# A change to a kernel

A Trainium2 kernel in raw Bass. Each change is traced through the code before it is run; then its result is given, and at the end why.

## The inputs

From the reference program:

~~~python
D_MODEL = 2048
BATCH = 1
SEQ = 256
DEPTH = 1
F32 = jnp.float32
CHUNK = 64
N_META = 16
N_MIXERS = 3
CONV_WIDTH = 31
MLA_HEADS = D_MODEL // 128
MLA_Q_LORA = D_MODEL // 4
MLA_KV_LORA = D_MODEL // 8
MLA_NOPE = 128
MLA_ROPE = 64
MLA_V = 128
ROPE_THETA = 10000.0
Q_BLOCK = 128
HGRN_HEAD_DIM = 128
HGRN_HEADS = D_MODEL // HGRN_HEAD_DIM
HGRN_BLOCK = 16
N_EXPERTS = 32
N_GROUPS = 4
EXPERTS_PER_GROUP = N_EXPERTS // N_GROUPS
TOP_K = 2
EXPERT_FF = D_MODEL // 4
MOE_BLOCK = 256
DEEPNORM_ALPHA = (2 * DEPTH) ** 0.25
DEEPNORM_BETA = (8 * DEPTH) ** -0.25
N_CONV_LAYERS = len(range(0, DEPTH, N_MIXERS))
N_MLA_LAYERS = len(range(1, DEPTH, N_MIXERS))
N_HGRN_LAYERS = len(range(2, DEPTH, N_MIXERS))
LN_EPS = 1e-5
RMS_EPS = 1e-6
kernel_name = 'hybrid_chunk_causal_conv_mla_hgrn2_moe'
~~~

The reference program's inputs, by name, type and shape:

~~~text
x: float32 [1, 256, 2048]
meta_tokens: float32 [16, 2048]
ln_mix_g: float32 [1, 2048]
ln_mix_b: float32 [1, 2048]
ln_ffn_g: float32 [1, 2048]
ln_ffn_b: float32 [1, 2048]
conv_pw1_w: float32 [1, 2048, 4096]
conv_pw1_b: float32 [1, 4096]
conv_dw_w: float32 [1, 31, 2048]
conv_dw_b: float32 [1, 2048]
conv_ln_g: float32 [1, 2048]
conv_ln_b: float32 [1, 2048]
conv_pw2_w: float32 [1, 2048, 2048]
conv_pw2_b: float32 [1, 2048]
mla_wdq: float32 [0, 2048, 512]
mla_q_norm_g: float32 [0, 512]
mla_wuq: float32 [0, 512, 3072]
mla_wdkv: float32 [0, 2048, 320]
mla_kv_norm_g: float32 [0, 256]
mla_wukv: float32 [0, 256, 4096]
mla_wo: float32 [0, 2048, 2048]
hgrn_w_in: float32 [0, 2048, 8192]
hgrn_lb_logits: float32 [1, 2048]
hgrn_norm_g: float32 [0, 128]
hgrn_wo: float32 [0, 2048, 2048]
router_w: float32 [2048, 32]
router_b: float32 [32]
moe_w_gate: float32 [1, 32, 2048, 512]
moe_w_up: float32 [1, 32, 2048, 512]
moe_w_down: float32 [1, 32, 512, 2048]
~~~

## The kernel

This version passes the check below. Parts that the changes do not touch are left out, as marked.

~~~python
import concourse.bass as bass
from concourse import mybir
from concourse.bass import ds
from contextlib import ExitStack
D = 2048
SEQ = 256
META = 16
LEN = META + SEQ
TAPS = 31
E = 32
GROUPS = 4
PER = E // GROUPS
FF = 512
P = 128
KT = D // P
TT = SEQ // P
SLOTS = 64
# ... lines 18 to 22 left out
RING = 12
# ... lines 24 to 27 left out
QUAD = 4
QUADS = E // QUAD
# ... lines 30 to 36 left out
PIECES = (4, 2)
# ... lines 38 to 40 left out
PAIR_OF = (0, 1, 2, 1)
# ... lines 42 to 44 left out
SQUARED = ((4, 8), (8, 12), (12, 14), (14, 15), (0, 4), (15, 16))
NORMED = ((0, 1), (1, 2), (2, 4), (4, 8), (8, 12), (12, 16))
def build(nc, xT_in, x_in, par_in, w1, w2, b2, ln1_g, ln1_b, ln2_g, ln2_b, rw_in, rb_in, wg, wu, wd, out):
# ... lines 48 to 51 left out
    with ctx:
        def sb(name, shape, dt=f32):
            return ctx.enter_context(nc.sbuf_tensor(name, shape, dt))
        def sem(name):
            return ctx.enter_context(nc.semaphore(name))
# ... lines 57 to 62 left out
        ring_xT = sb("ring", [P, RING * 2048 + KT * LEN])
        ring = ring_xT[:, 0:(RING + 2) * 2048].rearrange("p (s n) -> p s n", n=2048)
# ... lines 65 to 77 left out
        gain, bias = (conv[:, 8 * a:8 * a + 8, :].rearrange("p k t -> p (k t)") for a in range(2))
# ... lines 79 to 90 left out
        ones = sb("ones", [P, P])
        mean_w = sb("mean_w", [P, P])
        ident = sb("ident", [P, P])
# ... lines 94 to 100 stand in the diff
        logit_parts = glu_sig[:, 0, 0:SEQ]
        norm_tmp = glu_sig[:, 1, 0:TT]
        rb = sb("rb", [P, E])
        stats = sb("stats", [P, TT, 4, 6])
# ... lines 105 to 130 left out
        h_hi = terms_r[:, 0:16, :].rearrange("p (t b) (a n) -> p t (b a) n", t=TT, a=2)
        h_lo = gain_bias_r[:, :, :].rearrange("p t (k n) -> p t k n", n=P)
        def by_k(t, g):
            return h[:, t, g * 1024:(g + 1) * 1024].rearrange("p (n c) -> p c n", c=8)
        xgT = conv[:, :, :].rearrange("p k (i s) -> p k i s", i=QUAD)
# ... lines 136 to 141 left out
        result = ring[:, 0:TT, :]
        wd_end = wd.rearrange("e (f p) n -> e p f n", p=P)
        ps = ctx.enter_context(nc.psum_tensor("ps", [P, 8, 512], f32))
# ... lines 145 to 156 left out
        gfirst = ps[:, 7, small + 2 * TT * GROUPS:small + 2 * TT * GROUPS + TT]
        best_f = ps[:, 7, small + 32:small + 32 + 2 * TT].rearrange("p (t k) -> p t k", t=TT)
        ps_shift, ps_mean, ps_var = ps[:, 5, 0:SEQ], ps[:, 5, 0:SEQ], ps[:, 4, 0:SEQ]
# ... lines 160 to 171 stand in the diff
        w_first_in = [[sem(f"w{c}_piece{q}") for q in range(PIECES[c] - 1)] for c in range(2)]
        w_first_hi, w_first_lo = ([sem(f"{n}{c}_pieces") for c in range(2)] for n in ("w_hi", "w_lo"))
        par_s, x_s, b2_s, gain_s, bias_s, rw_s, rb_s = (
# ... lines 175 to 191 left out
        ones_r_s = sem("ones_r_s")
# ... lines 193 to 209 left out
        rows_ps = sem("rows_ps")
# ... lines 211 to 214 left out
        h_hi_s, h_lo_s = sem("h_hi"), sem("h_lo")
# ... lines 216 to 226 left out
        pT_sb = sem("pT_sb")
        x_ps = sem("x_ps")
        x_sb = sem("x_sb")
        add_ps = sem("add_ps")
        added = sem("added")
# ... lines 232 to 234 left out
        midT_sb = sem("midT_sb")
        y_sb = [sem("y_sb_act"), sem("y_sb_dve")]
        end_ps = sem("end_ps")
# ... lines 238 to 244 stand in the diff
        block = ctx.enter_context(nc.Block())
        def wait(eng, s, value):
            if isinstance(value, int) and value <= 0:
                return
            eng.wait_ge(s, value)
        w1_v = w1.rearrange("(p k) n -> p k n", k=KT)
        DVE_LOWS = (1,)
        def piece(c, q):
            size = KT // PIECES[c]
            return slice(q * size, (q + 1) * size)
# ... lines 255 to 261 left out
        def low_made(eng, n):
            if isinstance(n, int) and n <= max(DVE_LOWS):
# ... lines 264 to 275 left out
        wg_v = wg.rearrange("e (g p c) n -> e g p (c n)", g=2, c=8)
        wu_v = wu.rearrange("e (g p c) n -> e g p (c n)", g=2, c=8)
        wd_v = wd.rearrange("e (f p c) n -> e f p (c n)", p=P, c=2)
        LOADS = [("gate", 0, 0), ("up", 0, 2), ("gate", 1, 4), ("up", 1, 6), ("down", 0, 8), ("down", 1, 10)]
        def landed_before(s):
            return W_CHUNKS // RAW if s < RAW else 0
        def chunk_used(eng, s, items):
            if not (isinstance(items, int) and items <= 0):
# ... lines 284 to 295 stand in the diff
        def expert_of(m):
            return m % E
        def block_of(m):
# ... lines 299 to 312 left out
        def _(sp):
            def first_pieces(c, col, xT_v):
                for q in range(PIECES[c]):
# ... lines 316 to 318 left out
                    landed = w_first_in[c][q] if q < PIECES[c] - 1 else arrived[raw_slot(c)]
                    sp.dma_start(by_rows(ring[:, raw_slot(c), :])[:, ks, :], w1_v[:, ks, ds(col, P)]
                                 ).then_inc(landed, 16)
            def pw1_chunks(i, xT_v=None):
                for c in range(8):
# ... lines 324 to 329 left out
                    sp.dma_start(ring[:, raw_slot(c), :].rearrange("p (k n) -> p k n", k=KT),
                                 w1_v[:, :, ds(col, P)]).then_inc(arrived[raw_slot(c)], 16)
# ... lines 332 to 334 left out
            def pw2_chunk(k):
                n = W1_CHUNKS + k
                low_made(sp, n - RAW)
                sp.dma_start(ring[:, raw_slot(n), :], w2[k * P:(k + 1) * P, :]).then_inc(arrived[raw_slot(n)], 16)
# ... lines 339 to 345 left out
            for dst, src in ((gain_k, ln1_g), (bias_k, ln1_b)):
                sp.dma_start(dst[:, :].rearrange("p (g c) -> p g c", g=2),
                             src.rearrange("o (g p c) -> p (o g) c", g=2, c=8)).then_inc(cols_s, 16)
# ... lines 349 to 361 left out
            for w, at in enumerate(ROWS_AT):
                for part in range(2):
                    for g in range(2):
                        sp.dma_start(rows_r[at + part:at + part + 1, g * 1024:(g + 1) * 1024].bitcast(f32)
# ... lines 366 to 372 stand in the diff
                            sp.wait_ge(freed[last_use(kind, s)], n)
# ... lines 374 to 405 stand in the diff
                        sp.wait_ge(w_used, W_CHUNKS - PARTS + (s - RAW) // 2 + 1)
                    elif (kind, a) == ("up", 0):
                        sp.wait_ge(first_used, n + 1)
# ... lines 409 to 417 stand in the diff
            last = load_last(sp)
            with sp.Fori(1, MID_QUAD) as i:
                quad(i)
            with sp.If(quads > QUADS):
                with sp.Fori(MID_QUAD, late) as i:
                    quad(i)
# ... lines 424 to 430 stand in the diff
            for t, c in ((1, 0), (1, 1), (1, 2), (0, 0), (1, 3), (0, 1), (0, 2), (0, 3)):
                cols = slice(c * 512, (c + 1) * 512)
                sp.wait_ge((out_dve, out_pool)[t], c + 1)
                sp.dma_start(out[t * P:(t + 1) * P, cols], result[:, t, cols]).then_inc(out_s, 16)
            sp.wait_ge(out_s, 16 * 8)
        @block.gpsimd
        def _(pool):
            n_marks = [0]
            def mark(ins):
                n_marks[0] += 1
                ins.then_inc(marks, 1)
                pool.wait_ge(marks, n_marks[0])
            def const(ins):
                ins.then_inc(consts, 1)
            mark(nc.gpsimd.memset(minus_half[:, :], -0.5))
            const(nc.gpsimd.memset(ones[:, :], 1.0))
            const(nc.gpsimd.memset(ones_b[:, :], 1.0))
            const(nc.gpsimd.memset(mean_w[:, :], 1.0 / D))
            mark(nc.gpsimd.memset(ident[:, :], 0.0))
            const(nc.gpsimd.affine_select(out=ident[:, :], in_=ident[:, :], compare_op=ALU.not_equal, fill=1.0,
# ... lines 451 to 466 left out
            def pool_sum(tile, j):
                part = products_of(j)
                last = isinstance(tile, int) and tile == KT - 1
# ... lines 470 to 473 left out
                nc.gpsimd.tensor_tensor(part[:, 0, :], part[:, 0, :], part[:, 1, :], ALU.add
                                        ).then_inc(pool_steps if last else pooled, 1)
# ... lines 476 to 520 left out
            for n in range(4):
                t, g = n % 2, n // 2
                part = slice(8 * g, 8 * g + 8)
# ... lines 524 to 529 stand in the diff
                cols = slice(c * 512, (c + 1) * 512)
                pool.wait_ge(scaled_r, c + 1)
                nc.gpsimd.tensor_tensor(result[:, 1, cols], result[:, 1, cols], bias[:, cols], ALU.add
                                        ).then_inc(out_pool, 1)
        @block.scalar
        def _(act):
            def preload(func):
                act.preload_act_table(func)
            def high(n, c):
                act.wait_ge(arrived[raw_slot(c)], 16 * (n - c) // RAW + 16 * (c // RAW) + 16)
                wait(act, w_used, n - PARTS + 1)
                nc.scalar.activation(ring_r[:, hi_slot(c), :], ring[:, raw_slot(c), :], ACT.Copy
                                     ).then_inc(w_hi, 1)
            preload(ACT.Sigmoid)
            for c in range(2):
                for q in range(PIECES[c]):
                    ks, last = piece(c, q), q == PIECES[c] - 1
                    if c == 0:
                        act.wait_ge(xT_in_s[q], 16)
                        nc.scalar.activation(x_hi[:, ks, :], xT[:, ks, :], ACT.Copy).then_inc(x_hi_s, 1)
                    act.wait_ge(arrived[raw_slot(c)] if last else w_first_in[c][q], 16)
                    nc.scalar.activation(by_rows(ring_r[:, hi_slot(c), :])[:, ks, :],
                                         by_rows(ring[:, raw_slot(c), :])[:, ks, :], ACT.Copy
                                         ).then_inc(w_hi if last else w_first_hi[c], 1)
# ... lines 554 to 556 left out
            nc.scalar.activation(b2_parts[:, 0, :], b2_cols[:, :], ACT.Copy).then_inc(b2_hi, 1)
            act.wait_ge(par_s, 16)
            def gates_of(i):
                for j in range(4):
                    tile = 4 * i + j
                    last = isinstance(tile, int) and tile == KT - 1
                    at = tile * PAR
                    first = isinstance(tile, int) and tile == 0
                    def gate():
                        act.wait_ge(w_used, 2 * tile + 2)
                        wait(act, made, tile - 1)
                        nc.scalar.activation(glu_sig[:, j % 2, :], ps[:, 2 * PAIR_OF[j] + 1, 0:LEN], ACT.Sigmoid,
                                             bias=par[:, ds(at + 1, 1)]).then_inc(glu_s, 1)
# ... lines 570 to 574 left out
                    else:
                        high(2 * tile + PARTS, 2 * j + PARTS)
                        gate()
                        if isinstance(i, int) and tile == SHIFT_TILES + 1:
                            act.wait_ge(shift_ps, 1)
                            nc.scalar.activation(shift, ps_shift, ACT.Copy, scale=KT / SHIFT_TILES).then_inc(shifted, 1)
# ... lines 581 to 584 left out
                    for m in range(BEGUN):
                        k = DVE_TAPS + m
                        tap = par[:, ds(at + 5 + k, 1)]
                        if m == 0:
                            ins = nc.scalar.activation(running(j)[m], u[:, j % 2, k:k + SEQ], ACT.Identity,
                                                       scale=tap, bias=par[:, ds(at + 2, 1)])
                        else:
                            ins = nc.scalar.activation(running(j)[m], u[:, j % 2, k:k + SEQ], ACT.Copy, scale=tap)
                    ins.then_inc(begun, 1)
                    for m in range(SUMMED):
                        k = DVE_TAPS + BEGUN + m
                        ins = nc.scalar.activation(products_of(j)[:, m, :], u[:, j % 2, k:k + SEQ], ACT.Copy,
                                                   scale=par[:, ds(at + 5 + k, 1)])
                    ins.then_inc(pool_terms, 1)
# ... lines 599 to 601 left out
                    if isinstance(tile, int) and 0 < tile <= SHIFT_TILES:
                        keep_before(i, j)
            def keep_before(i, j):
                tile = 4 * i + j - 1
                act.wait_ge(taps, tile * TILE_OPS + TILE_OPS)
                nc.scalar.activation(conv[:, ds(tile, 1), :].rearrange("p o t -> p (o t)"),
# ... lines 608 to 614 stand in the diff
            gates_of(KT // 4 - 1)
            for c, (a, b) in enumerate(SQUARED):
                if (a, b) in SHIFTED:
# ... lines 618 to 629 left out
            nc.scalar.activation(minus_root, rstd_c, ACT.Copy, scale=-0.5).then_inc(root_2, 1)
# ... lines 631 to 639 left out
            for w, cols in enumerate((gain_k, bias_k)):
                nc.scalar.activation(ln_parts[:, w, 0, :], cols[:, :], ACT.Copy).then_inc(ln_hi, 1)
# ... lines 642 to 651 left out
            for n in range(4):
                t, half = n // 2, n % 2
                act.wait_ge(hT_ps, n + 1)
                nc.scalar.activation(hT[:, 8 * half:8 * half + 8, t * P:(t + 1) * P],
                                     ps[:, 4 * t + 2 * half:4 * t + 2 * half + 2, :]
                                     .rearrange("p b (k c) -> p (b k) c", c=P), ACT.Copy).then_inc(hT_sb, 1)
            act.wait_ge(logits, 1)
            nc.scalar.activation(logit_parts[:, 0:P], ps[:, 0, 0:P], ACT.Copy).then_inc(logit_sb, 1)
            def high_rows(n):
                t, g = n % 2, n // 2
                act.wait_ge(normed, t + 1)
                nc.scalar.activation(h_hi[:, t, 8 * g:8 * g + 8, :], by_k(t, g), ACT.Copy).then_inc(h_hi_s, 1)
# ... lines 664 to 670 left out
            def copy_x(i):
                chunk_used(act, UP_END, QUAD * i)
                for b in range(8):
                    act.wait_ge(x_ps, 8 * i + b + 1)
                    for k in (2 * b, 2 * b + 1):
                        ins = nc.scalar.activation(xgT[:, k, :, :].rearrange("p i s -> p (i s)"),
                                                   ps_x[:, b % 2, k % 2 * 256:(k % 2 + 1) * 256], ACT.Identity,
                                                   scale=gain_k[:, k:k + 1], bias=bias_k[:, k:k + 1])
                    ins.then_inc(x_sb, 1)
            def quad(i, ends=False):
                for q in range(QUAD):
                    n = QUAD * i + q
                    chunk_used(act, UP_END, n + 1)
                    wait(act, mid_done, n)
                    nc.scalar.activation(act_sb, ps_gu[:, q % 2 * 256:q % 2 * 256 + 256], ACT.Silu).then_inc(act_done, 1)
                    if q == QUAD - 1 and ends:
                        break
                    if q == QUAD - 1:
# ... lines 689 to 694 stand in the diff
            act.wait_ge(cols_s, 64)
            copy_x(0)
            quad(0)
            quads = load_quads(act)
            late = load_late(act)
            last = load_last(act)
# ... lines 701 to 707 left out
            quad(last, ends=True)
            act.wait_ge(add_ps, 16 * last + 8)
            for c in range(4):
                act.wait_ge(end_ps, c + 1)
                nc.scalar.activation(y[SLOTS:P, c * 512:c * 512 + 256], ps_y[0:SLOTS, c % 2, 0:256], ACT.Copy
                                     ).then_inc(end_y[0], 1)
                if c == 1:
                    act.wait_ge(gain2_s, 16)
                    for b in range(2):
                        nc.scalar.activation(ps_gain[:, b, :], gain[:, b * 512:(b + 1) * 512], ACT.Copy
                                             ).then_inc(gain_ps, 1)
            act.wait_ge(end_y[0], 3)
            act.wait_ge(end_y[1], 3)
            nc.scalar.activation(ps_gain[:, 2, :], gain[:, 2 * 512:3 * 512], ACT.Copy).then_inc(gain_ps, 1)
            act.wait_ge(rstd_2, 1)
            for c in range(4):
                act.wait_ge(centred_g, c + 1)
                part = result[:, 1, c * 512:(c + 1) * 512]
                nc.scalar.activation(part, part, ACT.Copy, scale=rstd[:, 1:2]).then_inc(scaled_r, 1)
        @block.vector
        def _(dve):
            n_step, n_root = [0], [0]
            def done(ins):
                n_step[0] += 1
                ins.then_inc(step, 1)
# ... lines 733 to 738 left out
            def refine(root, var, tmp, signal=None):
# ... lines 740 to 742 left out
                ins = nc.vector.tensor_tensor(root, root, tmp, ALU.mult)
                if signal is None:
                    done(ins)
                else:
                    ins.then_inc(signal, 1)
# ... lines 748 to 760 left out
            def make_u(tile):
                j = tile % 4
                dve.wait_ge(glu_s, tile + 1)
                nc.vector.scalar_tensor_tensor(
                    out=u[:, tile % 2, PAD:PAD + LEN], in0=ps[:, 2 * PAIR_OF[j], 0:LEN],
                    scalar=par[:, tile * PAR:tile * PAR + 1], in1=glu_sig[:, tile % 2, :],
                    op0=ALU.add, op1=ALU.mult).then_inc(made, 1)
# ... lines 768 to 936 left out
            def pick_slots(i, rank=rank):
                wait(dve, x_ps, 8 * i)
                wait(dve, weighted, i)
                nc.vector.tensor_tensor(
# ... lines 941 to 944 left out
                    .broadcast_to([P, TT, QUAD, SLOTS]), ALU.is_equal).then_inc(picked_s, 1)
# ... lines 946 to 950 left out
            for b in range(1, BLOCKS):
                ins = nc.vector.tensor_scalar(more[:, b:b + 1], most[:, :], float(b * SLOTS), float(QUADS),
# ... lines 953 to 961 left out
            for k in range(2):
                for t in range(TT):
                    nc.vector.tensor_tensor_reduce(out=picked[:, :], in0=score[:, t, :], in1=hot[:, k, t, :],
                                                   scale=1.0, scalar=0.0, op0=ALU.mult, op1=ALU.add,
# ... lines 966 to 968 left out
            done(nc.vector.tensor_tensor(gsum[:, :], gates[:, 0, :], gates[:, 1, :], ALU.add))
            done(nc.vector.reciprocal(gsum[:, :], gsum[:, :]))
            for k in range(2):
                ins = nc.vector.tensor_tensor(gates[:, k, :], gates[:, k, :], gsum[:, :], ALU.mult)
            done(ins)
            for t in range(TT):
                done(nc.vector.tensor_scalar(weight[:, t, :], hot[:, 0, t, :], gates[:, 0, t:t + 1], None, ALU.mult))
                done(nc.vector.scalar_tensor_tensor(out=weight[:, t, :], in0=hot[:, 1, t, :],
                                                    scalar=gates[:, 1, t:t + 1], in1=weight[:, t, :],
                                                    op0=ALU.mult, op1=ALU.add))
            def add_rows(adds, banks, skip_last=False):
                for k in banks:
                    if skip_last and k % 4 == 3:
                        continue
                    dve.wait_ge(add_ps, adds + k + 1)
                    part = h[:, k // 4, k % 4 * 512:(k % 4 + 1) * 512]
# ... lines 985 to 990 stand in the diff
                nc.vector.scalar_tensor_tensor(out=part, in0=part, scalar=ALPHA, in1=gain_1,
                                               op0=ALU.mult, op1=ALU.mult).then_inc(total_0, 1)
                dve.wait_ge(total_0, 2 * half + 1)
                nc.vector.scalar_tensor_tensor(out=part, in0=bias_1, scalar=ALPHA, in1=part,
                                               op0=ALU.mult, op1=ALU.add).then_inc(total_0, 1)
                dve.wait_ge(total_0, 2 * half + 2)
            def quad(i, ends=False, adds=None):
                if adds is None:
                    adds = 16 * i - 8 if not ends else last_adds
                dve.wait_ge(picked_s, i + 1)
                wait(dve, pT_ps, 2 * i)
                nc.vector.tensor_tensor(
# ... lines 1003 to 1030 stand in the diff
                        nc.vector.tensor_copy(pickT[:, :, :], ps_pT.rearrange("p (t c) -> p t c", t=TT)
                                              ).then_inc(pT_sb, 1)
                    if q == QUAD - 1 and ends:
# ... lines 1034 to 1041 stand in the diff
            late_adds = load_late_adds(dve)
            last = load_last(dve)
            last_adds = load_last_adds(dve)
# ... lines 1045 to 1049 left out
            with dve.Fori(0, QUADS - 1 - MID_QUAD) as i:
                quad(late + i, adds=late_adds + 16 * i)
            quad(last, ends=True)
            adds = 16 * last + 8
            def end_rows(c):
                dve.wait_ge(end_ps, c + 1)
                nc.vector.tensor_copy(y[SLOTS:P, c * 512 + 256:(c + 1) * 512], ps_y[SLOTS:P, c % 2, 0:256]
                                      ).then_inc(end_y[1], 1)
            def end_add(c):
# ... lines 1059 to 1071 stand in the diff
            end_add(0)
            end_rows(2)
            end_add(1)
# ... lines 1075 to 1077 left out
            for t in range(TT):
                ins = nc.vector.bn_aggr(mv[:, t, :], stats[:, t, :, :].rearrange("p c s -> p (c s)"))
            done(ins)
# ... lines 1081 to 1087 stand in the diff
            for c in range(2):
                dve.wait_ge(gain_ps, min(c, 2) + 1)
                centre(1, c).then_inc(centred_g, 1)
# ... lines 1091 to 1098 left out
            for c in range(5):
                if c < 4:
                    centre(0, c).then_inc(centred_0, 1)
                if c > 0:
                    cols = slice((c - 1) * 512, c * 512)
                    dve.wait_ge(centred_0, c)
                    nc.vector.scalar_tensor_tensor(out=result[:, 0, cols], in0=ps[:, SCALED_BANK[c - 1], :],
                                                   scalar=rstd[:, 0:1], in1=bias[:, cols],
                                                   op0=ALU.mult, op1=ALU.add).then_inc(out_dve, 1)
        @block.tensor
        def _(pe):
            def pw1_piece(c, q, part):
# ... lines 1111 to 1120 left out
                for k in range(ks.start, ks.stop):
                    mm = nc.tensor.matmul(ps[:, c, 0:LEN], w[:, k, :], (x_hi, x_lo, x_hi)[part][:, k, :],
                                          start=(part == 0 and k == 0), stop=(part == 2 and k == KT - 1))
                return mm
            def pw1_part(n, c, bank, part, ks):
# ... lines 1126 to 1131 left out
                for k in ks:
                    mm = nc.tensor.matmul(ps[:, bank, 0:LEN], w[:, k, :], x_part[:, k, :],
# ... lines 1134 to 1250 left out
            for t in range(TT):
                for k in range(KT):
# ... lines 1253 to 1256 left out
                    if k % 8 == 7:
                        mm.then_inc(hT_ps, 1)
            for t in range(TT):
# ... lines 1260 to 1264 left out
                mm.then_inc(logits, 1)
# ... lines 1266 to 1268 left out
            mm.then_inc(logits_T, 1)
            keep_clock(AFTER_LOGITS).then_inc(first_used, 1)
# ... lines 1271 to 1277 left out
            def gather(i, banks):
                pe.wait_ge(picked_s, i + 1)
                for b in banks:
                    wait(pe, x_sb, 8 * i + b - 1)
                    for kk in range(2):
                        for at, (part, t) in enumerate(((h_hi, 0), (h_hi, 1), (h_lo, 0), (h_lo, 1))):
                            mm = nc.tensor.matmul(ps_x[:, b % 2, kk * 256:(kk + 1) * 256],
                                                  part[:, t, 2 * b + kk, :],
                                                  pick[:, t, :, :].rearrange("p i s -> p (i s)"),
                                                  start=(at == 0), stop=(at == 3))
                    mm.then_inc(x_ps, 1)
            def rows_part(half):
                pe.wait_ge(ln_rows_s, 128)
                pe.wait_ge(pairs_s, 1)
                wait(pe, total_0, 2 * half)
                for at, bank in zip(ROWS_AT, ROWS_BANK):
                    for nb in range(2):
                        cols = slice(half * 1024 + nb * 512, half * 1024 + (nb + 1) * 512)
                        mm = nc.tensor.matmul(ps[:, bank + nb, :], ones_r[at:at + 2, :], rows_r[at:at + 2, cols],
                                              start=True, stop=True)
                mm.then_inc(rows_ps, 1)
            def landed(s, n):
                pe.wait_ge(arrived[s], 16 * (landed_before(s) + n) + 16)
            def combine(rows, pairs, adds, banks):
                pe.wait_ge(y_sb[0], rows)
                pe.wait_ge(y_sb[1], rows)
                pe.wait_ge(pT_sb, pairs)
                for k in banks:
                    t, cb = k // 4, k % 4
                    wait(pe, added, adds + max(k - 1, 0))
                    nc.tensor.matmul(ps_add[:, k % 2, :], pickT[:, t, :], y[:, cb * 512:(cb + 1) * 512],
                                     start=True, stop=True).then_inc(add_ps, 1)
            def combine_last(rows, pairs, adds, banks):
                pe.wait_ge(y_sb[0], rows)
                pe.wait_ge(y_sb[1], rows)
                pe.wait_ge(pT_sb, pairs)
                for k in banks:
                    t, cb = k // 4, k % 4
                    if cb == 3:
                        dst = ps_end[:, t, :]
                    else:
# ... lines 1319 to 1329 stand in the diff
                if c < 2:
                    pe.wait_ge(y_sb[0], n)
                    pe.wait_ge(y_sb[1], n)
# ... lines 1333 to 1335 left out
                for f in range(4):
                    for g in range(2):
                        mm = nc.tensor.matmul(ps_y[g * SLOTS:(g + 1) * SLOTS, c % 2, 0:256],
                                              midT[:, f % 2, (f // 2) * SLOTS:(f // 2 + 1) * SLOTS],
                                              ring[:, s, f * 512 + g * 256:f * 512 + (g + 1) * 256],
                                              start=(f == 0), stop=(f == 3))
                mm.then_inc(end_ps, 1)
            def end_combine(c, adds):
                pe.wait_ge(end_y[0], c + 1)
                pe.wait_ge(end_y[1], c + 1)
                for t in range(TT):
                    if c < 3:
                        pe.wait_ge(added, adds + 2 * max(c - 1, 0) + (t + 1 if c else 0))
                    nc.tensor.matmul(ps_add[:, t, :] if c < 3 else ps_end[:, t, :], pickT[:, t, :],
                                     y[:, c * 512:(c + 1) * 512], start=(c < 3), stop=True).then_inc(add_ps, 1)
            def quad(i, ends=False, adds=None):
                if adds is None:
                    adds = 16 * i - 8 if not ends else last_adds
                for q in range(QUAD):
                    n = QUAD * i + q
                    pair = 2 * i + q // 2
# ... lines 1357 to 1363 stand in the diff
                    for m in range(4):
                        g, half = m // 2, m % 2
# ... lines 1366 to 1387 stand in the diff
                                    ring[:, pair_of, c * FF + hh * 256:c * FF + (hh + 1) * 256],
# ... lines 1389 to 1403 stand in the diff
                    elif combines:
                        combine(n, pair, (adds, 16 * i)[q // 2], range(0, 4))
                    if q % 2 == 1:
                        pe.wait_ge(weighted, i + 1)
                        wait(pe, pT_sb, pair)
                        for t in range(TT):
                            mm = nc.tensor.transpose(ps_pT[:, t * P:(t + 1) * P],
                                                     pick_w[:, t, q - 1:q + 1, :].rearrange("p i s -> p (i s)"),
                                                     ident[:, :])
                        mm.then_inc(pT_ps, 1)
                    if q == QUAD - 1 and not ends:
                        gather(i + 1, range(0, 4))
                    pe.wait_ge(mid_done, n + 1)
                    wait(pe, midT_sb, n)
                    for c in range(2):
                        src = mid[:, c * P:(c + 1) * P] if ends and q == QUAD - 1 else mid[:, c::2]
                        mm = nc.tensor.transpose(ps_mid[:, c * P:(c + 1) * P], src, ident[:, :])
                    mm.then_inc(midT_ps, 1)
                    if early:
                        combine_last(n, pair, 16 * i, range(4, 8))
                    elif combines:
                        combine(n, pair, (adds, 16 * i)[q // 2], range(4, 8))
                    if q == QUAD - 1 and not ends:
# ... lines 1427 to 1436 stand in the diff
                    wait(pe, y_sb[0], n)
                    wait(pe, y_sb[1], n)
                    for f in range(4):
                        s = 8 + f
                        landed(8 + f // 2 * 2, n)
                        for nb in range(2):
                            for g in range(2):
                                mm = nc.tensor.matmul(ps_y[g * SLOTS:(g + 1) * SLOTS, nb, :],
                                                      midT[:, f % 2, (f // 2) * SLOTS:(f // 2 + 1) * SLOTS],
                                                      ring[:, s, g * 1024 + nb * 512:g * 1024 + (nb + 1) * 512],
# ... lines 1447 to 1452 stand in the diff
            quads = load_quads(pe)
            late = load_late(pe)
            late_adds = load_late_adds(pe)
            last = load_last(pe)
# ... lines 1457 to 1462 left out
            with pe.Fori(0, QUADS - 1 - MID_QUAD) as i:
                quad(late + i, adds=late_adds + 16 * i)
            quad(last, ends=True)
# ... lines 1466 to 1491 left out
~~~

## The check

Each version is built for the chip and then run in the instruction-level simulator with its race detector on. The run must end, and the outputs must be finite and agree with the reference within bounds. A version can fail by a data race, a semaphore race, a deadlock, NaN or inf, wrong values, a read of memory that it has not written, or a refusal by the build. The simulator fills memory that was never written with NaN and refuses most reads of bytes that still belong to an earlier tile. The race detector takes semaphore waits and drains, with what follows from them, as order. Queue order serves between TensorE's matmuls and transposes, except in the row-tile case below; on another engine it does not order a compute instruction's write after an earlier compute instruction's read, whatever the distance. It also counts as data races, when nothing orders them, two engines on one PSUM bank and 32-partition quadrant, reads included; two matmuls from different row tiles of one tiling mode into one bank and quadrant; and two Pool instructions in which different Q7 cores both read or both write the same 16 partitions, the cores being counted from each operand's start partition. A wait on an engine's compute instruction covers its earlier compute instructions. Most reads of SBUF or PSUM bytes last written under another tensor's name are refused, padding included.

## Change 1, to the kernel above

~~~diff
--- before.py
+++ after.py
@@ -94,7 +94,7 @@
         ident_alpha = sb("ident_alpha", [P, P])
         b2_cols = sb("b2_cols", [P, KT])
         b2_parts = sb("b2_parts", [P, 2, KT], f32r)
-        ones_r = sb("ones_r", [64, P], f32r)
+        ones_r = sb("ones_r", [P, P], f32r)
         before = sb("before", [P, P], bf16)
         ones_b = sb("ones_b", [P, P], bf16)
         rw = sb("rw", [P, KT * E])
@@ -160,12 +160,12 @@
         ps_end = ps[:, 4:6, :]
         ps_gain = ps[:, 0:3, :]
         SCALED_BANK = (6, 7, 3, 4)
-        ROWS_BANK = (6, 2)
-        ROWS_AT = (0, 32)
+        ROWS_BANK = (4, 6)
+        ROWS_AT = (64, 96)
         ps_gu, ps_mid, ps_pT = ps[:, 0, :], ps[:, 1, 0:256], ps[:, 1, 256:512]
         ps_y, ps_x, ps_add = ps[:, 2:4, :], ps[:, 4:6, :], ps[:, 6:8, :]
         arrived = [sem(f"arrived{s}") for s in range(RING)]
-        arrived_odd = sem("arrived_odd")
+        arrived_odd, arrived_h = sem("arrived_odd"), sem("arrived_h")
         first_used = sem("first_used")
         freed = [sem(f"freed{s}") for s in range(RING)]
         xT_in_s = [sem(f"xT{q}") for q in range(PIECES[0])]
@@ -238,7 +238,7 @@
         end_y = [sem("end_y_act"), sem("end_y_dve")]
         centred_g, scaled_r = sem("centred_g"), sem("scaled_r")
         rstd_2, centred_0, gain_ps = sem("rstd_2"), sem("centred_0"), sem("gain_ps")
-        total_0 = sem("total_0")
+        total_0, h_sum = sem("total_0"), sem("h_sum")
         gain2_s, bias2_s = sem("gain2_in"), sem("bias2_in")
         out_dve, out_pool = sem("out_dve"), sem("out_pool")
         out_s = sem("out_s")
@@ -284,12 +284,12 @@
                 eng.wait_ge(freed[s], items)
         def last_use(kind, s):
             return s // 4 * 4 + 3 if kind != "down" else s + 1
+        def n_is(n, value):
+            return isinstance(n, int) and n == value
         def in_halves(n):
-            return isinstance(n, int) and n == 1
+            return n_is(n, 1) or n_is(n, 2)
         def normed_in(k):
             return [a <= k < b for a, b in NORMED].index(True)
-        def in_advance(n):
-            return isinstance(n, int) and n == 2
         def n_is_first(n):
             return isinstance(n, int) and n == 0
         UP_END, DOWN_END = 7, 11
@@ -366,7 +366,34 @@
                                      .rearrange("o (p c) -> o p c", c=8),
                                      ln_parts[:, w, part, g * 8:(g + 1) * 8].bitcast(f32)).then_inc(ln_rows_s, 16)
             pw2_chunk(KT - 1)
-            def expert_chunks(n, e, q, ends=False):
+            def gate_ahead(m, e, odd):
+                sp.wait_ge(first_used, m)
+                slot = RING if odd else 0
+                sp.dma_start(ring[:, slot:slot + 2, :].rearrange("p a n -> p (a n)"),
+                             wg_v[ds(e, 1), 0, :, :].rearrange("o p n -> (o p) n")
+                             ).then_inc(arrived_odd if odd else arrived[0], 16)
+            def first_up_in_h(e):
+                sp.wait_ge(h_lo_s, 4)
+                sp.dma_start(h[:, :, :].rearrange("p a n -> p (a n)"),
+                             wu_v[ds(e, 1), 0, :, :].rearrange("o p n -> (o p) n")).then_inc(arrived_h, 16)
+            def second_in_halves(e):
+                for half in range(2):
+                    if half == 0:
+                        sp.wait_ge(freed[2], 1)
+                    else:
+                        sp.wait_ge(first_used, 2)
+                    for w_v, slot in ((wg_v, 0), (wu_v, 2)):
+                        src = w_v[ds(e, 1), 0, :, :].rearrange("o p n -> (o p) n")
+                        sp.dma_start(ring[:, slot + half, :], src[:, half * 2048:(half + 1) * 2048]
+                                     ).then_inc(arrived[slot + half], 16)
+            def expert_chunks(n, e, q, after=None, own=False, ends=False):
+                if n_is(n, 1):
+                    first_up_in_h(e)
+                    second_in_halves(e + 1)
+                elif not n_is_first(n) and after is not None:
+                    gate_ahead(n + 1, after, q % 2 == 0)
+                elif own:
+                    gate_ahead(n, e, q % 2 == 1)
                 for kind, a, s in LOADS:
                     if ends and kind == "down":
                         for c in (2 * a, 2 * a + 1):
@@ -374,32 +401,23 @@
                             sp.dma_start(ring[:, 8 + c, :].rearrange("p (f n) -> p f n", f=4),
                                          wd_end[e, :, :, c * 512:(c + 1) * 512]).then_inc(arrived[8 + c], 16)
                         continue
+                    if (kind, a) == ("gate", 0) and not n_is_first(n):
+                        continue
+                    if (kind, a) == ("up", 0) and (n_is(n, 1) or n_is(n, 2)):
+                        continue
                     if a == 1 and kind != "down" and q % 2 == 1:
                         s = {"gate": 6, "up": 4}[kind]
                     w_v = {"gate": wg_v, "up": wu_v, "down": wd_v}[kind]
                     src = w_v[ds(e, 1), a, :, :].rearrange("o p n -> (o p) n")
-                    if (kind, a) == ("gate", 0) and in_advance(n):
+                    if in_halves(n) and kind != "down":
                         continue
-                    if (kind, a) == ("gate", 0) and not n_is_first(n):
-                        odd = q % 2
-                        sp.wait_ge(first_used, n)
-                        s = RING if odd else 0
-                        sp.dma_start(ring[:, s:s + 2, :].rearrange("p a n -> p (a n)"), src
-                                     ).then_inc(arrived_odd if odd else arrived[0], 16)
-                        continue
-                    if in_halves(n) and kind != "down":
+                    if in_halves(n) and (kind, a) == ("down", 0):
                         for half in range(2):
-                            if (a, half) == (0, 1):
-                                sp.wait_ge(first_used, n + 1)
-                            else:
-                                sp.wait_ge(freed[4 * a + 2 + half], n)
-                            sp.dma_start(ring[:, s + half, :], src[:, half * 2048:(half + 1) * 2048]
-                                         ).then_inc(arrived[s + half], 16)
-                            if a == 0:
-                                ahead = wg_v[ds(e + 1, 1), 0, :, :].rearrange("o p n -> (o p) n")
-                                sp.dma_start(ring[:, half, :], ahead[:, half * 2048:(half + 1) * 2048]
-                                             ).then_inc(arrived[half], 16)
-                        continue
+                            sp.wait_ge(freed[6 + half], n)
+                            for part_v, slot in ((wg_v, 4 + n % 2 * 2), (wu_v, 6 - n % 2 * 2)):
+                                part = part_v[ds(e, 1), 1, :, :].rearrange("o p n -> (o p) n")
+                                sp.dma_start(ring[:, slot + half, :], part[:, half * 2048:(half + 1) * 2048]
+                                             ).then_inc(arrived[slot + half], 16)
                     if n_is_first(n) and s < RAW:
                         low_made(sp, W_CHUNKS - RAW + s + 1)
                     elif n_is_first(n):
@@ -409,9 +427,12 @@
                     else:
                         sp.wait_ge(freed[last_use(kind, s)], n)
                     sp.dma_start(ring[:, s:s + 2, :].rearrange("p a n -> p (a n)"), src).then_inc(arrived[s], 16)
+                if n_is_first(n):
+                    gate_ahead(1, after, True)
             def quad(i):
                 for q in range(QUAD):
-                    expert_chunks(QUAD * i + q, expert_of(QUAD * i + q), q)
+                    m = QUAD * i + q
+                    expert_chunks(m, expert_of(m), q, after=expert_of(m + 1))
             quad(0)
             quads = load_quads(sp)
             late = load_late(sp)
@@ -424,7 +445,7 @@
             with sp.Fori(0, QUADS - 1 - MID_QUAD) as i:
                 quad(late + i)
             for q in range(QUAD):
-                expert_chunks(QUAD * last + q, E - QUAD + q, q, ends=(q == QUAD - 1))
+                expert_chunks(QUAD * last + q, E - QUAD + q, q, own=(q > 0), ends=(q == QUAD - 1))
             sp.wait_ge(freed[UP_END], QUAD * last + QUAD)
             sp.dma_start(gain, ln2_g.broadcast_to([P, D])).then_inc(gain2_s, 16)
             sp.dma_start(bias, ln2_b.broadcast_to([P, D])).then_inc(bias2_s, 16)
@@ -524,6 +545,12 @@
                 pool.wait_ge(h_hi_s, n + 1)
                 nc.gpsimd.tensor_tensor(h_lo[:, t, part, :], by_k(t, g), h_hi[:, t, part, :].bitcast(f32),
                                         ALU.subtract).then_inc(h_lo_s, 1)
+            pool.wait_ge(first_used, 3)
+            for n in range(4):
+                t, g = n % 2, n // 2
+                part = slice(8 * g, 8 * g + 8)
+                nc.gpsimd.tensor_tensor(by_k(t, g), h_hi[:, t, part, :].bitcast(f32), h_lo[:, t, part, :].bitcast(f32),
+                                        ALU.add).then_inc(h_sum, 1)
             inverse_root(1 + TT, rstd[:, :], mv[:, :, 1])
             pool.wait_ge(bias2_s, 16)
             for c in range(4):
@@ -608,7 +635,7 @@
                                      running((j + 3) % 4)[1], ACT.Copy).then_inc(kept, 1)
             gates_of(0)
             act.wait_ge(consts, N_CONSTS)
-            nc.scalar.activation(ones_r[:, :], ones[0:64, :], ACT.Copy).then_inc(ones_r_s, 1)
+            nc.scalar.activation(ones_r[:, :], ones[:, :], ACT.Copy).then_inc(ones_r_s, 1)
             gates_of(1)
             with act.Fori(2, KT // 4 - 1) as i:
                 gates_of(i)
@@ -689,6 +716,8 @@
                         copy_x(i + 1)
                     chunk_used(act, DOWN_END, n + 1)
                     wait(act, add_ps, 8 * (2 * i + q // 2))
+                    if n_is(n, 1):
+                        act.wait_ge(rows_ps, 2)
                     half = slice(q % 2 * SLOTS, (q % 2 + 1) * SLOTS)
                     nc.scalar.activation(y[half, 0:1024], ps_y[0:SLOTS, :, :].rearrange("p b n -> p (b n)"), ACT.Copy
                                          ).then_inc(y_sb[0], 1)
@@ -985,6 +1014,7 @@
                     nc.vector.tensor_tensor(part, part, ps_add[:, k % 2, :], ALU.add).then_inc(added, 1)
             def scale_rows(half):
                 dve.wait_ge(rows_ps, half + 1)
+                dve.wait_ge(h_sum, 2 * half + 2)
                 part = h[:, :, half * 1024:(half + 1) * 1024]
                 gain_1, bias_1 = (ps[:, bank:bank + 2, :].rearrange("p (o b) n -> p o (b n)", o=1)
                                   .broadcast_to([P, TT, 1024]) for bank in ROWS_BANK)
@@ -1003,28 +1033,28 @@
                     pick_w[:, :, :, :], pick[:, :, :, :].bitcast(f32),
                     weight[:, :, ds(expert_of(QUAD * i), QUAD)].rearrange("p t (i o) -> p t i o", o=1)
                     .broadcast_to([P, TT, QUAD, SLOTS]), ALU.mult).then_inc(weighted, 1)
-                if isinstance(i, int):
-                    dve.wait_ge(h_lo_s, 4)
-                    scale_rows(0)
                 if not ends:
                     pick_slots(i + 1)
-                if isinstance(i, int):
-                    scale_rows(1)
                 for q in range(QUAD):
                     n = QUAD * i + q
                     pair = 2 * i + q // 2
                     combines = q % 2 == 0 and not (q == 0 and isinstance(i, int))
+                    if ends and q == 2:
+                        add_rows(16 * i, range(0, 2))
                     dve.wait_ge(act_done, n + 1)
                     wait(dve, midT_ps, n)
                     up = 256 - q % 2 * 256
                     nc.vector.tensor_tensor(mid, act_sb, ps_gu[:, up:up + 256], ALU.mult).then_inc(mid_done, 1)
                     if combines:
-                        add_rows((adds, 16 * i)[q // 2], range(0, 4), skip_last=ends and q == 2)
+                        add_rows((adds, 16 * i)[q // 2], range(2 if ends and q == 2 else 0, 4),
+                                 skip_last=ends and q == 2)
                     dve.wait_ge(midT_ps, n + 1)
                     chunk_used(dve, DOWN_END, n)
                     nc.vector.tensor_copy(midT, ps_mid.rearrange("p (c s) -> p c s", c=2)).then_inc(midT_sb, 1)
                     if combines:
                         add_rows((adds, 16 * i)[q // 2], range(4, 8), skip_last=ends and q == 2)
+                    if n_is(n, 1):
+                        scale_rows(0)
                     if q % 2 == 1:
                         dve.wait_ge(pT_ps, pair + 1)
                         wait(dve, add_ps, 8 * pair)
@@ -1034,8 +1064,12 @@
                         break
                     chunk_used(dve, DOWN_END, n + 1)
                     wait(dve, add_ps, 8 * pair)
+                    if n_is(n, 1):
+                        dve.wait_ge(rows_ps, 2)
                     nc.vector.tensor_copy(y[q % 2 * SLOTS:(q % 2 + 1) * SLOTS, 1024:2048],
                                           ps_y[SLOTS:P, :, :].rearrange("p b n -> p (b n)")).then_inc(y_sb[1], 1)
+                    if n_is(n, 1):
+                        scale_rows(1)
             quad(0)
             quads = load_quads(dve)
             late = load_late(dve)
@@ -1059,13 +1093,11 @@
                 cols = slice(c * 512, (c + 1) * 512)
                 for t in range(TT):
                     dve.wait_ge(add_ps, adds + 2 * c + t + 1)
-                    if c < 3:
-                        nc.vector.tensor_tensor(h[:, t, cols], h[:, t, cols], ps_add[:, t, :], ALU.add
-                                                ).then_inc(added, 1)
+                    rows = ps_add[:, t, :] if c < 3 else ps_end[:, t, :]
+                    nc.vector.tensor_tensor(h[:, t, cols], h[:, t, cols], rows, ALU.add).then_inc(added, 1)
                 for t in range(TT):
-                    if c < 3:
-                        dve.wait_ge(added, adds - 2 + 2 * c + t + 1)
-                    ins = nc.vector.bn_stats(stats[:, t, c, :], h[:, t, cols] if c < 3 else ps_end[:, t, :])
+                    dve.wait_ge(added, adds - 2 + 2 * c + t + 1)
+                    ins = nc.vector.bn_stats(stats[:, t, c, :], h[:, t, cols])
                 return ins
             end_rows(0)
             end_rows(1)
@@ -1081,7 +1113,7 @@
             nc.vector.tensor_scalar(mv[:, :, 1], mv[:, :, 1], LN_EPS, None, ALU.add).then_inc(var_ready, 1)
             def centre(t, c):
                 cols = slice(c * 512, (c + 1) * 512)
-                src, by = (h[:, t, cols], ps_gain[:, c, :]) if c < 3 else (ps_end[:, t, :], gain[:, cols])
+                src, by = h[:, t, cols], ps_gain[:, c, :] if c < 3 else gain[:, cols]
                 return nc.vector.scalar_tensor_tensor(
                     out=ps[:, SCALED_BANK[c], :] if t == 0 else result[:, 1, cols], in0=src,
                     scalar=mv[:, t, 0:1], in1=by, op0=ALU.subtract, op1=ALU.mult)
@@ -1319,11 +1351,7 @@
                         dst = ps_add[:, k % 2, :]
                         pe.wait_ge(added, adds + (0, 0, 1, 1, 3, 3, 4)[k])
                     nc.tensor.matmul(dst, pickT[:, t, :], y[:, cb * 512:(cb + 1) * 512],
-                                     start=(cb < 3), stop=(cb < 3)).then_inc(add_ps, 1)
-            def prime_end(adds):
-                pe.wait_ge(added, adds)
-                for t in range(TT):
-                    nc.tensor.matmul(ps_end[:, t, :], ident[:, :], h[:, t, 3 * 512:4 * 512], start=True, stop=False)
+                                     start=True, stop=(cb < 3)).then_inc(add_ps, 1)
             def end_down(c, n):
                 s = 8 + c
                 landed(s, n if c % 2 == 0 else 0)
@@ -1357,7 +1385,7 @@
                     combines = q % 2 == 0 and not (q == 0 and isinstance(i, int))
                     early = ends and q == 2
                     if early:
-                        prime_end(16 * last)
+                        pe.wait_ge(added, 16 * last)
                         combine_last(n, pair, 16 * i, range(0, 2))
                     wait(pe, act_done, n)
                     wait(pe, mid_done, n)
@@ -1366,22 +1394,34 @@
                         s = 4 * g + half
                         odd = g == 0 and q % 2 == 1
                         pair_of = slice(s + 2, RING + s + 1, RING - 2) if odd else slice(s, s + 3, 2)
-                        if in_halves(n) and half == 1:
-                            if g == 1:
-                                landed(s, 0)
-                            landed(s + 2, 0)
-                        elif in_advance(n) and m == 1:
+                        in_h = n_is(n, 1) and g == 0
+                        if in_halves(n) and m == 3:
+                            landed(5, n - 1)
+                            landed(7, n - 1)
+                        elif n_is(n, 2) and m == 1:
                             landed(1, 0)
+                            landed(3, 0)
                         else:
                             if odd:
                                 pe.wait_ge(arrived_odd, 16 * (2 * i + q // 2) + 16)
                             else:
                                 landed(4 * g, n if g == 1 else 2 * i + q // 2)
-                            landed(4 * g + 2, n)
+                            if in_h:
+                                pe.wait_ge(arrived_h, 16)
+                            elif g == 0 and not n_is_first(n):
+                                landed(2, n - 1)
+                            else:
+                                landed(4 * g + 2, n)
                         if q == 0:
                             pe.wait_ge(x_sb, 8 * i + 2 * m + 2)
                         for c in range(4):
-                            for hh in range(2):
+                            for a, w in enumerate((h[:, half, :], ring[:, RING + half, :]) if in_h else ()):
+                                for hh in range(2):
+                                    mm = nc.tensor.matmul(
+                                        ps_gu[hh * SLOTS:(hh + 1) * SLOTS, a * 256:(a + 1) * 256],
+                                        xgT[:, 4 * m + c, q, :], w[:, c * FF + hh * 256:c * FF + (hh + 1) * 256],
+                                        start=(m == 0 and c == 0 and a == 0), stop=False)
+                            for hh in range(0 if in_h else 2):
                                 mm = nc.tensor.matmul(
                                     ps_gu[hh * SLOTS:(hh + 1) * SLOTS, :].rearrange("p (a f) -> p a f", a=2),
                                     xgT[:, 4 * m + c, q, :],
@@ -1389,15 +1429,15 @@
                                     start=(m == 0 and c == 0), stop=(m == 3 and c == 3))
                         if m == 1:
                             mm.then_inc(first_used, 1)
-                        elif half == 1 or n_is_first(n):
+                        elif half == 1 or n_is_first(n) or n_is(n, 1) and m == 2:
                             mm.then_inc(freed[s + 2], 1)
-                        if n_is_first(n) and m < 2:
+                        if n_is_first(n) and m < 3:
                             if m == 0:
                                 pe.wait_ge(h_lo_s, 4)
-                            gather(0, (range(3, 5), range(5, 8))[m])
-                        if n_is_first(n) and m < 2:
-                            rows_part(m)
-                    if isinstance(i, int) and q == 0:
+                            gather(0, (range(3, 5), range(5, 7), range(7, 8))[m])
+                    if n_is(n, 1):
+                        rows_part(0)
+                    if n_is(n, 2):
                         pe.wait_ge(total_0, 4)
                     if early:
                         combine_last(n, pair, 16 * i, range(2, 4))
@@ -1427,10 +1467,11 @@
                         gather(i + 1, range(4, 8))
                     pe.wait_ge(midT_sb, n + 1)
                     if q == QUAD - 1 and ends:
-                        pe.wait_ge(pT_sb, pair + 1)
                         end_down(0, n)
                         for c in range(1, 4):
                             end_down(c, n)
+                            if c == 1:
+                                pe.wait_ge(pT_sb, pair + 1)
                             end_combine(c - 1, 16 * last + 6)
                         end_combine(3, 16 * last + 6)
                         break
@@ -1447,6 +1488,8 @@
                                                       start=(f == 0), stop=(f == 3))
                         if f % 2 == 1:
                             mm.then_inc(freed[s], 1)
+                    if n_is(n, 1):
+                        rows_part(1)
             pe.wait_ge(h_lo_s, 2)
             gather(0, range(0, 3))
             quad(0)
~~~

### Trace

1. The hunks, in order:
- `ones_r` grows from 64 to 128 partitions.
- `ROWS_BANK` becomes (4, 6) and `ROWS_AT` (64, 96). Semaphores `arrived_h` and `h_sum` are new. `in_halves` covers n = 1 and 2.
- SP: gate halves are fetched one expert ahead. Expert 1's first up half goes into `h`. Expert 2's first halves go into slots 0 to 3. The second halves of experts 1 and 2 are fetched in halves.
- Pool: rebuilds `h` as `h_hi + h_lo`.
- ACT: full `ones_r` copy, and a `rows_ps` wait at n = 1.
- DVE: `scale_rows` moves into n = 1, an `add_rows` is split, and `end_add`/`centre` use `h` for c = 3.
- PE: `prime_end` is gone. The `in_h` matmuls, new landed counts, regrouped `gather`, moved `rows_part`, and a later `pT_sb` wait are new.

2. `first_used` has one increment after the logits, then one at each m = 1, so expert n brings it to n+2. `gate_ahead(m, ...)` waits for m, which means expert m-2 has finished its first half.
- m = 1: value 1, slots 12 and 13, the same wait as before.
- m = 3: value 3, expert 1 done with 12 and 13.
- m = 4: value 4, expert 2 done with 0 and 1.
- Middle trip m = 4i+4: expert 4i+2 done, the same slot pair.

SP issues all loads of expert m-2 before that wait, so no cycle arises.

In the last quad, q = 0 takes the gate fetched by the trip before, and `own=(q > 0)` fetches the rest. That needs `expert_of(4*last)` to be 28. It holds if `last` is one below a multiple of 8, as `E - QUAD + q` presupposes. The loader itself is left out.

3. Are the landed counts right with expert 1's up half missing from `arrived[2]`? The increments come from experts 0, 2, 3, 4 and on. `landed(2, n - 1)` gives 1 for n = 2 and 2 for n = 3. These match.
- `arrived[0]` counts experts 0, 2, 4, against `2*i + q//2`: 0, 1, 2.
- `arrived_odd`: 16 for n = 1, 32 for n = 3.
- `arrived[1]` and `arrived[3]` get one extra increment each, and `landed(1, 0)`, `landed(3, 0)` ask for it.
- `arrived[5]` and `arrived[7]` get one for n = 1 and one for n = 2, against `n - 1`: 0, 1.
- `arrived[4]` and `arrived[6]` get one per expert.

Two increments of one semaphore are never in flight together. Each reload waits for `first_used` or `freed`, which PE raises after its landed wait.

4. Is every slot free before its halved load?
- `freed[2] >= 1` follows n = 0, m = 0, which read slots 0 and 2. `first_used >= 2` follows m = 1, which read 1 and 3.
- Second halves wait `freed[6+half], n`. `freed[6]` is raised at n = 0 and, by `n_is(n, 1) and m == 2`, at n = 1, so it reaches 2 for n = 2. `freed[7]` rises for every n.
- Slots at n = 1: gate 6, up 4. PE at odd q takes a = 1 from slot 6, and ACT reads column 256 as the gate. At n = 2 gate 4, up 6. Consistent.

5. `first_up_in_h` writes all of `h` after `h_lo_s >= 4`. Who still reads `h`? Each Pool subtract waits for its `h_hi_s`, so the ACT reads are finished. The PE transposes of `h` precede the first `first_used` increment, and SP waited for that in `gate_ahead(1, ...)`. DVE's normalisation precedes `normed`. The DMA is ordered.

PE waits `arrived_h, 16` and reads `h[:, half, :]`, 2048 fp32 elements per half in the same (c n) layout as a ring slot.

6. Does the accumulation in bank 0 survive the split? At m = 0, c = 0 the matmuls with a = 0 use start for hh = 0 and hh = 1, on partitions 0-63 and 64-127. The Trainium skill's PSUM page says a start clears the bits of the whole bank on the quadrants written. The a = 1 matmuls follow without start, find clear bits and overwrite. No start follows a = 1, so nothing is lost. Columns 0-255 are up (`h`) and 256-511 gate (slot 12), matching the [2, 12] pair order.

7. Pool waits `first_used >= 3`, after expert 1's m = 1, PE's last weight read from `h`. PE had waited for `h_lo_s` and `arrived_h`, so Pool's read of `h_lo` and its overwrite of the DMA data are ordered. The sum restores `h` up to the split's rounding. n = 0, 1 give columns 0-1023 of both t, so `h_sum >= 2*half + 2` suits `scale_rows(half)`. All operands are SBUF and start at partition 0.

8. `gather(0)` is now 0-2, 3-4, 5-6, 7. Expert 0 waits `x_sb` 2, 4, 6, 8 at m = 0 to 3, with 3, 5, 7, 8 blocks issued. No deadlock. DVE's `pick_slots(1)` waits `x_ps` 8, which needs nothing later from DVE.

9. `rows_part(0)` in n = 1 writes banks 4-7. Banks 4 and 5 were last read by `copy_x(0)`, and PE waited `x_sb >= 8`. Banks 6 and 7 get their first combine at n = 2, after `total_0 >= 4`. `gather(1)` comes at n = 3. Row tile 64 writes only banks 4 and 5, tile 96 only 6 and 7, so these two row tiles share no bank. The TensorE page allows starts at 64 and 96. `rows_r` is declared in omitted lines, so its height and alias cannot be checked. The new `rows_ps` waits before `y[64:128]` fit rows kept there.

10. Can n = 1 lock up? PE issues `rows_part(0)` before its `mid_done` wait. DVE does mid, midT, then `scale_rows(0)` with `rows_ps` 1 and `h_sum` 2, both available. PE runs the down matmuls needing `y_sb` 1 from expert 0, then `rows_part(1)` on `total_0` 2. ACT and DVE then pass `rows_ps` 2, and `scale_rows(1)` makes `total_0` 4. PE's wait for it is after n = 2's first matmuls, in bank 0 only. No cycle, and DVE's bank reads end before PE rewrites them.

11. The end: `combine_last` at cb = 3 now starts banks 4 and 5 fresh, and `end_combine(3)` adds with start false. No other start touches those banks between. DVE adds the result to `h`. `added` before the end is 16*last+6, and after (c, t) it is 16*last+6+2c+t+1, which is `adds - 2 + 2*c + t + 1`. So c = 3 is covered. The early `add_rows(..., range(0, 2))` waits for combines that PE issues before `wait(pe, act_done, n)`. The rest covers 2, 4, 5, 6, the same order of increments.

`centre(0, 3)` writes bank 4 after DVE's read there was waited for through `added`. For c = 3 both inputs are SBUF, with equal start quadrants. `src, by = h..., ps_gain... if c < 3 else gain...` parses as the intended pair.

12. `pT_sb, pair + 1` is awaited after `end_down(1)` and before `end_combine(0)`, the first reader of the new `pickT`. `end_down` touches only banks 2 and 3. DVE's copy needs `add_ps` 8*pair, already produced. Closed.

13. Nothing printed fails. The riskiest access is the weight DMA into `h`, closed before it by `sp.wait_ge(h_lo_s, 4)` with `first_used`, and after it by `pool.wait_ge(first_used, 3)` and `dve.wait_ge(h_sum, 2 * half + 2)`. What remains is the unseen declaration of `rows_r`. The forecast is a pass.

Verdict before the run: it passes the check (chance of passing: 83 in 100).

### Result

The version failed with a data race.

~~~text
PsumBankConflict: PSUM bank conflict (core 0): Activation WRITE(ps) and the earlier DVE READ(ps) both use PSUM bank 1, partitions 0-31, and nothing orders them: the earlier instruction is DVE instruction #846 and engine Activation is only synchronized with DVE instructions through #845.
Prior Instruction I-3776 : DVE TensorCopy wait:S[add_ps]>=R[DVE_tmp_3760] out=[dt.float32@pickT_set:[[256, 128], [1, 256]]] in=[dt.float32@ps_set+768:[[4096, 128], [1, 256]]]  update:S[pT_sb]++1
Current Instruction I-1808 : ACT Activation out=[dt.float32@ps_set+512:[[4096, 128], [1, 512]]] in=[dt.float32@conv_set+512:[[4096, 128], [1, 512]], 0, 1, 0] func=ActivationFunctionType.Copy  update:S[gain_ps]++1
~~~

## Trying a fix

The current instruction is ACT's `ps_gain[:, b, :]` write at b = 1: offset 512, bank 1. The prior one, DVE #846, is `tensor_copy(pickT...)`, reading `ps_pT` at offset 768, also bank 1. ACT is synchronized only through #845, before that copy. In the last expert DVE copies `midT`, then `pickT`. ACT writes after `end_ps` 2, which follows `end_down(1)`. PE formerly waited `pT_sb, pair + 1` before `end_down(0)`, so `end_ps` carried the copy. The change moved that wait behind `end_down(1)`; now `end_ps` 2 carries only `midT_sb`. Step 12 considered PE's banks and missed ACT's. ACT must wait for the copy: pair is 2*last+1, so the count is 2*last+2. Waiting in ACT keeps PE's later wait. Bank 0 is covered by `mid_done`, bank 2 by `end_y[1]`.

~~~diff
--- before.py
+++ after.py
@@ -743,4 +743,5 @@
                 if c == 1:
                     act.wait_ge(gain2_s, 16)
+                    act.wait_ge(pT_sb, 2 * last + 2)
                     for b in range(2):
                         nc.scalar.activation(ps_gain[:, b, :], gain[:, b * 512:(b + 1) * 512], ACT.Copy
~~~

The wait orders both gain copies after the last `pickT` copy. Every quad raises `pT_sb` twice, so 2*last+2 is its final count. DVE's copy needs only `pT_ps` and `add_ps` at 16*last+8, which PE supplies before `end_down(0)`, so no cycle forms. The register expression resembles the printed `16 * last + 8`. What remains is a second fault near the end that this one hid, such as in the rebuilt fourth column block or the values of `h`. Chance of passing: 86 in 100.

The patched version passed the check.

The patched version passed, so the run bears out the cause; it was not run on a chip. The patch cures the fault, since the wait counts the last `pickT` copy itself. It keeps PE's later wait. It also holds back the bank 0 gain copy, which did not need it. PE's `pT_sb` wait could instead go just before `end_down(1, n)`, so that `end_ps` 2 carries it.

## Why change 1 failed

The deciding rule is the check's: two engines on one PSUM bank and 32-partition quadrant need an order, reads included. Before the change, PE's wait ahead of the first `end_ps` increment gave ACT that order.

A chip is exposed too. The Trainium skill's PSUM page says that overlapping ACT and DVE accesses to one bank and quadrant raise `PSUM_COLLISION`. A colliding reader mostly gets wrong data, while a write that collides only with a read landed intact. If ACT ran first, it would also overwrite columns 256 to 511 before DVE read them.

The trace in hindsight. Step 12 went wrong. Its sentence "`end_down` touches only banks 2 and 3" is true, but it does not support the conclusion "Closed". It looked for the first reader of the new `pickT`, and did not ask which other engines inherited the moved wait through `end_ps`.

The printed code showed it. `ps_gain = ps[:, 0:3, :]` and `ps_pT`, which is `ps[:, 1, 256:512]`, both stand in the first changed PSUM hunk's context. The ACT loop waits `end_ps, c + 1` and writes `ps_gain[:, b, :]` for b = 0 and 1 at c = 1. The new PE wait comes only after the second `end_ps` increment.

Step 13's claim that nothing printed fails falls with it, as does its choice of the `h` load as the riskiest access. Step 11 looked at the end phase for banks 4 and 5 but not for banks 0 to 2. The slot and semaphore counts of steps 2 to 4 and 11 hold on recount. The patched version adds the missing order in ACT.

To carry over. When a wait is moved later past an instruction that signals a semaphore, list every engine that waits on that semaphore and check which of its accesses relied on the moved wait. Include views under another name in the same PSUM bank.
